# A change to a kernel

A Trainium2 kernel in raw Bass. Each change is traced through the code before it is run; then its result is given, and at the end why.

## The inputs

From the reference program:

~~~python
D_MODEL = 1024
BATCH = 1
SEQ = 1024
DEPTH = 2
DEC_BATCH = 8
DEC_SEQ = 8
PAST_LEN = 1024
PAGE_SIZE = 128
N_MIXERS = 2
N_A = (DEPTH + 1) // 2
N_B = DEPTH // 2
RW_HEAD = 64
RW_HEADS = D_MODEL // RW_HEAD
RW_DECAY_LORA = 64
RW_AAA_LORA = 64
RW_GATE_LORA = 160
RW_GN_EPS = 64e-5
ATT_GROUPS = ((128, 1), (512, 4), (2048, 16))
N_GROUPS = 3
ATT_HEADS = 8
ATT_HEAD_DIM = 64
ATT_WIDTH = ATT_HEADS * ATT_HEAD_DIM
ATT_SCALE = ATT_HEAD_DIM ** -0.5
ROT_DIM = ATT_HEAD_DIM // 4
ROPE_THETA = 500000.0
D_FF = 2816
CONV_W = 3
NORM_EPS = 1e-6
F32 = jnp.float32
kernel_name = 'hybrid_rwkv7_dilated_swa_convffn_step'
_drawn_inputs = setup_inputs
def setup_inputs(seed: int = 0) -> dict:
    key = jax.random.key(seed)
    ks = iter(jax.random.split(key, 64))
    nrm = lambda shape, scale=1.0: jax.random.normal(next(ks), shape, F32) * scale
    D = D_MODEL
    H, N = RW_HEADS, RW_HEAD
    F2 = 2 * D_FF
    wl = [min(w, PAST_LEN) for (w, _) in ATT_GROUPS]
    kvshape = lambda L: (N_B, DEC_BATCH, L, 2, ATT_HEADS, ATT_HEAD_DIM)
    return {
        'x_prompt': nrm((BATCH, SEQ, D)),
        'x_sample': nrm((DEC_BATCH, DEC_SEQ, D)),
        'state_shift': nrm((N_A, DEC_BATCH, D)),
        'state_wkv': nrm((N_A, DEC_BATCH, H, N, N), 0.3),
        'cache_kv_w128': nrm(kvshape(wl[0])),
        'cache_kv_w512': nrm(kvshape(wl[1])),
        'cache_kv_w2048': nrm(kvshape(wl[2])),
        'state_conv': nrm((DEPTH, DEC_BATCH, CONV_W - 1, F2)),
        'norm_g': 1.0 + nrm((DEPTH, 4, D), 0.05),
        'rw_mu': jax.random.uniform(next(ks), (N_A, 6, D), F32),
        'rw_wr': nrm((N_A, D, D), D ** -0.5),
        'rw_wk': nrm((N_A, D, D), D ** -0.5),
        'rw_wv': nrm((N_A, D, D), D ** -0.5),
        'rw_wo': nrm((N_A, D, D), D ** -0.5),
        'rw_w0': nrm((N_A, D), 0.5),
        'rw_w1': nrm((N_A, D, RW_DECAY_LORA), D ** -0.5),
        'rw_w2': nrm((N_A, RW_DECAY_LORA, D), 0.3 * RW_DECAY_LORA ** -0.5),
        'rw_a0': nrm((N_A, D), 0.5),
        'rw_a1': nrm((N_A, D, RW_AAA_LORA), D ** -0.5),
        'rw_a2': nrm((N_A, RW_AAA_LORA, D), 0.3 * RW_AAA_LORA ** -0.5),
        'rw_g1': nrm((N_A, D, RW_GATE_LORA), D ** -0.5),
        'rw_g2': nrm((N_A, RW_GATE_LORA, D), RW_GATE_LORA ** -0.5),
        'rw_kk': 0.85 + nrm((N_A, D), 0.05),
        'rw_ka': 1.0 + nrm((N_A, D), 0.05),
        'rw_rk': nrm((N_A, H, N), 0.1),
        'rw_lnx_g': 1.0 + nrm((N_A, D), 0.05),
        'rw_lnx_b': nrm((N_A, D), 0.02),
        'at_wqkv': nrm((N_B, D, 3 * N_GROUPS * ATT_WIDTH), D ** -0.5),
        'at_wo': nrm((N_B, ATT_WIDTH, D), ATT_WIDTH ** -0.5),
        'ff_wup': nrm((DEPTH, D, F2), D ** -0.5),
        'ff_conv_w': nrm((DEPTH, CONV_W, F2), CONV_W ** -0.5),
        'ff_conv_b': nrm((DEPTH, F2), 0.02),
        'ff_wdown': nrm((DEPTH, D_FF, D), D_FF ** -0.5),
    }
def setup_inputs(seed=0):
    import zlib
    import numpy as np
    out = dict(_drawn_inputs(seed))
    spreads = {}
    factors = {}
    for name, (base, spread) in spreads.items():
        noise = np.random.default_rng([zlib.crc32(name.encode()), seed]).standard_normal(out[name].shape)
        drawn = base * np.exp(spread * noise) if base else spread * noise
        out[name] = __import__('jax').numpy.asarray(drawn.astype(out[name].dtype))
    for name, factor in factors.items():
        out[name] = (out[name] * factor).astype(out[name].dtype)
    return out
~~~

## The kernel

This version passes the check below. Parts that the changes do not touch are left out, as marked.

~~~python
from contextlib import ExitStack
import numpy as np
import concourse.bass as bass
from concourse import mybir
F32 = mybir.dt.float32
ACT = mybir.ActivationFunctionType
ALU = mybir.AluOpType
AX = mybir.AxisListType
D, SEQ, NB, NS = 1024, 1024, 8, 8
P = 128
KT = D // P
T = SEQ + NB * NS
DFF = 2816
FT = DFF // P
PAIRS, HD, C = D // 128, 64, 64
# ... lines 16 to 22 left out
TB = [(0, 384), (384, 384), (768, 320)]
# ... lines 24 to 37 left out
        self.ps = ctx.enter_context(nc.psum_tensor("ps", [P, 8, 512], F32))
# ... lines 39 to 61 left out
def rmsnorm(m, gain, src):
# ... lines 63 to 66 left out
    with ExitStack() as ctx:
# ... lines 68 to 71 left out
        def _(act):
# ... lines 73 to 77 left out
            for b, (t0, n) in enumerate(TB):
                act.activation(rs[:, 0, t0:t0 + n], m.ps[:, b, 0:n], ACT.Sqrt,
                               bias=m.eps[:, 0:1], scale=1.0 / D).then_inc(rooted, 1)
        @block.tensor
        def _(pe):
            for k in range(KT):
                pe.wait_ge(squared, KT * u + k + 1)
                for b, (t0, n) in enumerate(TB):
# ... lines 86 to 89 left out
        def _(dve):
            for b, (t0, n) in enumerate(TB):
# ... lines 92 to 98 left out
def tail(m, a, layer, src, kt, weights, mixed, reload=None):
    nc = m.nc
    PADW = SEQ + 2 + NB * (NS + 2)
    NBLK = len(TB)
# ... lines 103 to 109 left out
    at = {u: n + 1 for n, u in enumerate(ups)}
    with ExitStack() as ctx:
        sem = lambda n: ctx.enter_context(nc.semaphore(f"t{layer}_{n}"))
        wo_first, wo_rest = sem("wo_first"), sem("wo_rest")
        xin = sem("xin") if reload is not None else None
# ... lines 115 to 119 left out
        y_out = sem("y_out") if g_next is None else None
# ... lines 121 to 124 left out
        wot = m.big[:, KT * T:KT * T + KT * kt * P].rearrange("p (n k c) -> p n k c", n=KT, c=P)
# ... lines 126 to 134 left out
        BW = TB[0][1]
# ... lines 136 to 139 left out
        SQ, ACC, TMP = zip(buffers(m.big, 17 * T), buffers(m.tmp, 0))
        ROOT = [[m.small[:, 12 * p + 6 * n:12 * p + 6 * n + 3] for n in range(2)] for p in range(2)]
        RINV = [[m.small[:, 12 * p + 6 * n + 3:12 * p + 6 * n + 6] for n in range(2)] for p in range(2)]
        norms = [2, 2 if g_next is not None else 1]
        subs = lambda b: [(j * P, min(P, TB[b][1] - j * P)) for j in range((TB[b][1] + P - 1) // P)]
# ... lines 145 to 150 left out
        def _(sp):
            sp.dma_start(wot[:, 0], weights[0]).then_inc(wo_first, 16)
            sp.dma_start(wot[:, 1:KT], weights[1:KT].rearrange("n p k c -> p n k c")).then_inc(wo_rest, 16)
            if reload is not None:
# ... lines 155 to 159 left out
            for f in range(FT):
                s = f % 2
                for q in range(2):
                    if f >= 2:
                        sp.wait_ge(up, at[f - 2, q, 2])
# ... lines 165 to 169 left out
            sp.wait_ge(up, at[FT - 2, 1, 2])
            sp.dma_start(wdt[0][:, 0:16, :], a["wdown"][layer, 0, :, 0:16, :]).then_inc(wd_head, 16)
            keep_rows(FT - 2)
            sp.wait_ge(up, at[FT - 1, 0, 2])
            sp.dma_start(wdt[0][:, 16:FT, :], a["wdown"][layer, 0, :, 16:FT, :]).then_inc(wd_last, 16)
            keep_rows(FT - 1)
            sp.wait_ge(up, at[FT - 1, 1, 2])
# ... lines 177 to 181 left out
            if g_next is None:
                for b, (t0, n) in enumerate(TB):
# ... lines 184 to 189 left out
        def _(pe):
# ... lines 191 to 204 left out
            def mixer(b, k):
                u = KT * b + k
                t0, n = TB[b]
# ... lines 208 to 211 left out
                for c in range(kt):
                    mm = pe.matmul(m.ps[:, u % 6, 0:n], wot[:, k, c, :], src[:, c, t0:t0 + n], start=(c == 0), stop=(c == kt - 1))
# ... lines 214 to 225 left out
            def expand(f, q, b):
                t0, n = TB[b]
                pe.wait_ge(wup[f % 2][q], 16 * (f // 2 + 1))
                if f:
                    pe.wait_ge(padded, at[f - 1, q, b])
                elif b < 2:
# ... lines 232 to 248 left out
            for b, (t0, n) in enumerate(TB):
                for k in range(KT):
# ... lines 251 to 254 left out
                    elif u % 2:
# ... lines 256 to 281 left out
        def _(act):
            def square(p, n, b, k, x):
                w = TB[b][1]
                if k == 0:
# ... lines 286 to 289 left out
                    dst = ACC[p][n][:, b % 2 if n == 0 else 0, 0:w]
                else:
# ... lines 292 to 294 left out
                    dst = SQ[p][n][:, slot(n, b, k), 0:w]
                return act.activation(dst, x, ACT.Square)
            def root(p, n, b):
                act.wait_ge(stat, count(p, n, b))
                act.activation(ROOT[p][n], m.ps[:, 6, 0:3], ACT.Sqrt, bias=m.eps[:, 0:1], scale=1.0 / D).then_inc(rooted, 1)
            def take(p, b, k):
                u = KT * b + k
                t0, n = TB[b]
                act.wait_ge(product, NU * p + u + 1)
                out = mixed if p == 0 else m.H
                act.activation(out[:, k, t0:t0 + n], m.ps[:, u % 6, 0:n], ACT.Copy)
                square(p, 0, b, k, m.ps[:, u % 6, 0:n]).then_inc(taken, 1)
            def squares(p, b):
                t0, n = TB[b]
# ... lines 309 to 323 left out
            for s in range(4):
                act.activation(hp[:, s, 0:2], m.ident[:, 0:2], ACT.Copy, scale=0.0)
            for n, (f, q, b) in enumerate(ups):
# ... lines 327 to 330 left out
                t0, w = TB[b]
                row = hp[:, 2 * (f % 2) + q, :]
                if b == 0:
# ... lines 334 to 336 left out
                    act.activation(pview(row)[:, :, 0:2],
                                   vec[:, f % 2, 8 + 16 * q:24 + 16 * q].rearrange("p (b s) -> p b s", b=NB), ACT.Copy)
                act.wait_ge(up, at[f, q, b])
                ps = m.ps[:, 3 * q + b, 0:w]
                if b < 2:
                    act.activation(row[:, 2 + t0:2 + t0 + w], ps, ACT.Copy).then_inc(padded, 1)
                else:
                    act.activation(row[:, 2 + t0:2 + SEQ], ps[:, 0:SEQ - t0], ACT.Copy)
                    act.activation(pview(row)[:, :, 2:2 + NS], ps[:, SEQ - t0:w].rearrange("p (b s) -> p b s", b=NB),
                                   ACT.Copy).then_inc(padded, 1)
# ... lines 347 to 356 left out
        def _(dve):
            def add_up(p, n, b, k):
                w = TB[b][1]
# ... lines 360 to 366 left out
            def residual(p, b, x, gain):
                t0, w = TB[b]
# ... lines 369 to 380 left out
            def normed(p, b, gain):
                t0, w = TB[b]
# ... lines 383 to 412 left out
            for f in range(FT):
                s = f % 2
                gate = hid[:, f, :]
# ... lines 416 to 418 left out
                for q, dst in enumerate((gate, cval)):
                    row = hp[:, 2 * s + q, :]
                    dve.wait_ge(padded, at[f, q, 2])
# ... lines 422 to 426 left out
                    parts = ((dst[:, 0:SEQ], lambda j: row[:, j:j + SEQ]), (sview(dst), lambda j: pview(row)[:, :, j:j + NS]))
# ... lines 428 to 436 left out
                dve.tensor_tensor(gate, gate, cval, ALU.mult).then_inc(hidden, 1)
# ... lines 438 to 440 left out
        def _(pool):
            for p in range(2):
                for b, (t0, w) in enumerate(TB):
                    if (p, b) == (0, 0) and reload is not None:
# ... lines 445 to 452 left out
def rwkv_inputs(m, a, scratch):
# ... lines 454 to 456 left out
    NU = 3 * PAIRS
    with ExitStack() as ctx:
# ... lines 459 to 465 left out
        lora = tiles(m.big, 16 * T, 3, T)
# ... lines 467 to 470 left out
        prev = tiles(m.tmp, KT * L1 + 48, KT, NB)
# ... lines 472 to 474 left out
        def _(sp):
            sp.dma_start(mu, a["mu"]).then_inc(params, 16)
            sp.dma_start(prev, a["shiftT"]).then_inc(params, 16)
# ... lines 478 to 500 left out
        def _(dve):
# ... lines 502 to 504 left out
            for k in range(KT):
# ... lines 506 to 508 left out
                ins = dve.tensor_tensor(xs[:, :, 0], prev[:, k, :], hs[:, :, 0], ALU.subtract)
# ... lines 510 to 518 left out
        def _(pe):
            u = 0
            for j, cols in enumerate(((0, 64), (64, 128), (128, 256), (256, 288))):
# ... lines 522 to 525 left out
                for b, (t0, n) in enumerate(TB):
# ... lines 527 to 535 left out
            for j in range(3):
                with pe.Fori(0, PAIRS // 2) as i:
                    for s in range(2):
                        pe.wait_ge(wload[s], i * 16 + (16 + 64 * j))
                        pe.wait_ge(mixed, 32 + 8 * j)
                        for b, (t0, n) in enumerate(TB):
# ... lines 542 to 548 left out
        def _(act):
            for j, (tile, lo, rows, func) in enumerate(((0, 0, 64, ACT.Tanh), (0, 64, 64, ACT.Copy),
                                                        (1, 0, 128, ACT.Sigmoid), (2, 0, 32, ACT.Sigmoid))):
                for b, (t0, n) in enumerate(TB):
                    act.wait_ge(product, 3 * j + b + 1)
                    act.activation(lora[lo:lo + rows, tile, t0:t0 + n], m.ps[lo:lo + rows, 3 * (j % 2) + b, 0:n],
                                   func).then_inc(copied, 1)
            with act.Fori(0, NU // 2) as i:
                for s in range(2):
                    for b, (t0, n) in enumerate(TB):
                        act.wait_ge(product, i * 6 + (12 + 3 * s + b + 1))
                        act.activation(stage[:, s, t0:t0 + n], m.ps[:, 3 * s + b, 0:n], ACT.Copy).then_inc(copied, 1)
def rwkv_core(m, a, scratch):
    nc = m.nc
    G3 = [(0, 6), (6, 12), (12, NCH)]
# ... lines 564 to 570 stand in the diff
                                                  (i, "x2"), (i, "y2")]
# ... lines 572 to 592 stand in the diff
    def numbered(first, before, after, end):
        order = list(first)
        for i in range(PAIRS):
            order += [(i - 1, n) for n in before if i] + [(i, n) for n in after[0]]
# ... lines 597 to 601 left out
    with ExitStack() as ctx:
        sem = lambda n: ctx.enter_context(nc.semaphore(f"rw_{n}"))
        ld_r = [sem(f"load_r{n}") for n in range(2)]
        consts, zeroed, ld_k, ld_v, ld_w, ld_g, ld_s, out_s = (
            sem(n) for n in ("consts", "zeroed", "load_k", "load_v", "load_lora", "load_gate", "load_state",
                             "state_out"))
        full, outd, outa, yfull, ytaken, am = (
# ... lines 609 to 615 left out
        V, G, Kk, SG, A, LS, EP, EI, B, K = (row(m.big, n) for n in (0, 1, 2, 3, 4, 5, 6, 7, 8, 9))
        YT, SQ = row(m.big, 10), row(m.big, 11)
# ... lines 618 to 622 left out
        lora = tiles(m.big, 16 * T, 3, T)
# ... lines 624 to 637 left out
        lw = small(2 * P).rearrange("p (n j) -> p n j", n=2)
        lg = small(2 * P).rearrange("p (n j) -> p n j", n=2)
        pv = small(8 * PAIRS).rearrange("p (i n) -> p i n", i=PAIRS)
# ... lines 641 to 646 left out
        PW0, PA0, PKK, PKA, PRK, PLG, PLB = range(7)
        col = lambda i, j: pv[:, i, j:j + 1]
        bc = lambda ap, n: ap.unsqueeze(1).broadcast_to([ap.shape[0], n, ap.shape[1]])
        halves = ((0, 64), (64, 128))
        heads = (slice(0, 64), slice(64, 128))
        EVENTS = ("q0", "diff", "rkr", "inv", "ready")
        def prepared(i, event):
            return 5 * i + EVENTS.index(event) + 1
        def bank(i, st, g, c0=0, c1=None):
            n = G3[g][1] - G3[g][0] if c1 is None else c1
# ... lines 657 to 662 stand in the diff
            who, before = TAKEN[i, st]
            eng.wait_ge({"d": outd, "a": outa, "y": ytaken}[who], before + g + 1)
        block = ctx.enter_context(nc.Block())
        @block.sync
        def _(sp):
            def fetch(dst, n, signal):
                sp.dma_start(dst, scratch[n]).then_inc(signal, 16)
            sp.dma_start(lw, a["lw2"][0, :, 0:2, :]).then_inc(ld_w, 16)
            sp.dma_start(pv, a["pv"].rearrange("i p n -> p i n")).then_inc(consts, 16)
            fetch(Kk, PAIRS, ld_k)
            for t, n in ((reset, "c_reset"), (ms, "c_masks"), (two, "c_two"), (bones, "c_bones"),
                         (mean64, "c_mean64"), (rowb, "c_rowb")):
                sp.dma_start(t, a[n]).then_inc(consts, 16)
            for lo, hi in halves:
                sp.dma_start(lm[lo:hi], a["c_level"][lo:hi, :, lo:hi]).then_inc(consts, 16)
            fetch(Rt[0], 0, ld_r[0])
# ... lines 679 to 685 stand in the diff
                    sp.wait_ge(prep_d, prepared(i, "ready"))
                    fetch(Kk, PAIRS + i + 1, ld_k)
                    if i:
# ... lines 689 to 695 stand in the diff
                sp.dma_start(lg, a["lw2"][i, :, 2:4, :]).then_inc(ld_g, 16)
                if i:
                    sp.wait_ge(std, (i - 1) * 17 + 17)
                    sp.dma_start(a["o_state"][i - 1], sout).then_inc(out_s, 16)
                    sp.dma_start(sbc, a["s0c"][i]).then_inc(ld_s, 16)
                if i < LAST:
                    wait_full(sp, i, "vt", 2)
                    fetch(V, 2 * PAIRS + i + 1, ld_v)
            sp.wait_ge(std, LAST * 17 + 17)
            sp.dma_start(a["o_state"][LAST], sout).then_inc(out_s, 16)
            sp.wait_ge(out_s, 16 * PAIRS)
        @block.gpsimd
        def _(pool):
            pool.memset(qm, 0.0).then_inc(zeroed, 1)
            pool.wait_ge(consts, 9 * 16)
            for i in range(PAIRS):
                for g, (c0, c1) in enumerate(G3):
                    wait_taken(pool, i, "at", g)
                    pool.tensor_tensor(AMc[:, c0:c1, :], ATc[:, c0:c1, :], bc(lm[:, 0, :], c1 - c0), ALU.mult).then_inc(am, 1)
                pool.wait_ge(acts, ACTS[i, "U"])
                pool.tensor_tensor(um, bc(Us, NB), rowb.unsqueeze(2).broadcast_to([P, NB, HD]), ALU.mult)
                pool.tensor_tensor(vm, bc(VTc[:, SC, :], NB), rowb.unsqueeze(2).broadcast_to([P, NB, HD]),
# ... lines 718 to 728 stand in the diff
            def roots(j):
                act.wait_ge(small_ps, SUMS[j, "keys"])
                act.activation(rootk, m.ps[:, 6, 0:18], ACT.Sqrt).then_inc(acts, 1)
            def powers(j):
                act.wait_ge(prep_d, prepared(j, "diff"))
                act.activation(EP, LS, ACT.Exp, scale=-DEC)
                act.activation(SG, SG, ACT.Exp, scale=-DEC)
            def inverse_powers(j):
                wait_full(act, j, "bonus", 2)
                act.activation(EI, LS, ACT.Exp, scale=DEC)
                act.drain()
                act.activation(pend[j % 2][:, 0:PC], EP[:, C - 1:SEQ:C], ACT.Copy)
                act.activation(pend[j % 2][:, PC:PC + NB], EP[:, SEQ + NS - 1:T:NS], ACT.Copy).then_inc(acts, 1)
            def out(i, st, dst, scale=1.0):
                for g, (c0, c1) in enumerate(G3):
                    wait_full(act, i, st, g)
                    act.activation(dst[:, c0:c1, :], bank(i, st, g), ACT.Copy, scale=scale).then_inc(outa, 1)
            def take_y(i, g):
                t0, n = TB[g]
                act.wait_ge(yfull, 3 * i + g + 1)
                act.activation(YT[:, t0:t0 + n], flat(i, "Y", g), ACT.Copy).then_inc(ytaken, 1)
            def deviations(i):
                wait_taken(act, i, "mean", 2)
                act.activation(SQ, YT, ACT.Square).then_inc(acts, 1)
            def deviation_roots(i):
# ... lines 754 to 772 stand in the diff
                if i:
                    deviations(i - 1)
                out(i, "bt", BTc)
                if i:
                    deviation_roots(i - 1)
                out(i, "kt", KTc)
                out(i, "vt", VTc)
                act.wait_ge(prep_d, prepared(i, "ready"))
                dst = qm.rearrange("p (b x) -> p b x", x=C + NS)[:, :, 0:NS]
                act.activation(dst, Qt[i % 2][:, SEQ:T].rearrange("p (b s) -> p b s", b=NB), ACT.Copy).then_inc(acts, 1)
                out(i, "qt", QTc)
                if ahead:
                    squares(ahead)
                out(i, "bv", BVc)
# ... lines 787 to 790 left out
                if ahead:
                    inverse_powers(ahead)
                out(i, "G", Gc, scale=-1.0)
                act.wait_ge(small_ps, SUMS[i, "U"])
# ... lines 795 to 810 stand in the diff
        @block.vector
        def _(dve):
            def normal_key(j):
# ... lines 814 to 825 stand in the diff
            def bonus_terms(j):
                dve.wait_ge(ld_r[j % 2], 16 * (j // 2 + 1))
                dve.drain()
                dve.scalar_tensor_tensor(out=EI, in0=Rt[j % 2], scalar=col(j, PRK), in1=Kk, op0=ALU.mult,
# ... lines 830 to 835 left out
            def unit_keys(j):
                for g, (t0, n) in enumerate(TB):
                    wait_full(dve, j, "kn", g)
                    dve.tensor_tensor(Qt[j % 2][:, t0:t0 + n], Qt[j % 2][:, t0:t0 + n], flat(j, "kn", g), ALU.mult).then_inc(outd, 1)
            def bonuses(j):
                dve.wait_ge(ld_v, 16 * (j + 1))
                for g, (t0, n) in enumerate(TB):
                    wait_full(dve, j, "bonus", g)
                    dve.tensor_tensor(BB[j % 2][:, t0:t0 + n], V[:, t0:t0 + n], flat(j, "bonus", g), ALU.mult).then_inc(outd, 1)
            def scale_a(j):
                wait_taken(dve, j, "kn", 2)
                dve.tensor_tensor(A, A, Qt[j % 2], ALU.mult)
# ... lines 848 to 850 left out
            def scale_q(j):
                dve.tensor_tensor(Qt[j % 2], Qt[j % 2], SG, ALU.mult)
            def scale_b(j):
                dve.drain()
                dve.tensor_tensor(B, A, EI, ALU.mult)
# ... lines 856 to 860 left out
            def mask(i, st, which, dst):
                for g, (c0, c1) in enumerate(G3):
                    wait_full(dve, i, st, g)
                    for s0, s1, sampled in split(g):
                        ins = dve.tensor_tensor(dst[:, s0:s1, :], bank(i, st, g, s0 - c0, s1 - c0),
                                                bc(ms[:, which + 2 * sampled, :], s1 - s0), ALU.mult)
                    ins.then_inc(outd, 1)
            def center(i):
                for g, (t0, n) in enumerate(TB):
                    wait_full(dve, i, "mean", g)
                    dve.tensor_tensor(YT[:, t0:t0 + n], YT[:, t0:t0 + n], flat(i, "mean", g), ALU.subtract).then_inc(outd, 1)
# ... lines 872 to 880 left out
            def finish(i):
                for g, (t0, n) in enumerate(TB):
                    wait_full(dve, i, "vn", g)
                    dve.scalar_tensor_tensor(out=YT[:, t0:t0 + n], in0=YT[:, t0:t0 + n], scalar=col(i, PLG), in1=flat(i, "vn", g),
                                             op0=ALU.mult, op1=ALU.mult).then_inc(outd, 1)
                dve.drain()
                dve.scalar_tensor_tensor(out=YT, in0=YT, scalar=col(i, PLB), in1=BB[i % 2], op0=ALU.add, op1=ALU.add)
                wait_taken(dve, i, "g", 2)
                dve.drain()
                dve.tensor_tensor(m.H[:, i, :], YT, G, ALU.mult).then_inc(done, 1)
# ... lines 891 to 894 left out
            def update(i, st, dst):
                for g, (c0, c1) in enumerate(G3):
                    wait_full(dve, i, st, g)
                    dve.tensor_tensor(dst[:, c0:c1, :], dst[:, c0:c1, :], bank(i, st, g), ALU.subtract).then_inc(outd, 1)
# ... lines 899 to 913 left out
            for i in range(PAIRS):
                ahead = i + 1 if i < LAST else None
                mask(i, "at", 0, ATc)
# ... lines 917 to 936 left out
                    dve.tensor_tensor(Xc[:, c0:c1, :], bc(two, c1 - c0), bank(i, "t0", g), ALU.subtract).then_inc(outd, 1)
# ... lines 938 to 991 left out
                for c in range(1, PC):
                    dve.wait_ge(stp, i * 16 + c)
                    dst = Sc[:, c, :] if c < PC - 1 else sout[:, 8, :]
                    dve.scalar_tensor_tensor(out=dst, in0=m.ps[:, 6 + c % 2, 0:HD], scalar=pend[i % 2][:, c:c + 1],
                                             in1=Nc[:, c, :], op0=ALU.mult, op1=ALU.add).then_inc(std, 1)
            center(LAST)
            sample_state(LAST)
            inverse_deviations(LAST)
            finish(LAST)
        @block.tensor
        def _(pe):
            def free(i, st, g):
                if BEFORE[i, st] is not None:
                    wait_taken(pe, *BEFORE[i, st], g)
            def project(i, st, g, parts):
                t0, n = TB[g]
                free(i, st, g)
# ... lines 1009 to 1022 stand in the diff
                    mm = pe.matmul(m.ps[:, bank_, 2 * j:2 * j + 2], src[:, t0:t0 + P], bones[:, 0:P:64], start=True, stop=True)
                mm.then_inc(small_ps, 1)
            def spread(i, st, inv):
                for g in range(3):
                    free(i, st, g)
                    for j in range(3 * g, 3 * g + 3):
                        rows = slice(0, P) if j < 8 else slice(64, P)
                        for h, r in enumerate(heads):
                            mm = pe.matmul(m.ps[r, 3 * SLOT[i, st] + g, (j - 3 * g) * P:(j - 3 * g) * P + (P if j < 8 else 64)],
                                           inv[rows, 2 * j + h:2 * j + h + 1].broadcast_to([P if j < 8 else 64, 64]),
                                           m.ident[rows, rows], start=True, stop=True)
                    mm.then_inc(full, 1)
# ... lines 1035 to 1039 left out
            def key_norms(j):
                pe.wait_ge(prep_d, prepared(j, "inv"))
                spread(j, "kn", invk)
            def bonus(j):
                pe.wait_ge(prep_d, prepared(j, "rkr"))
                for g in range(3):
                    project(j, "bonus", g, [(bones, EI)])
            def means(i):
                for g in range(3):
                    wait_taken(pe, i, "Y", g)
                    project(i, "mean", g, [(mean64, YT)])
# ... lines 1051 to 1056 left out
            def chunks(i, st, parts, before=None, last=NCH):
                for g, (c0, c1) in enumerate(G3):
                    free(i, st, g)
                    if before is not None:
                        before(g)
                    for c in range(c0, min(c1, last)):
                        for q, (lhs, rhs) in enumerate(parts):
                            for r in heads:
                                mm = pe.matmul(m.ps[r, 3 * SLOT[i, st] + g, (c - c0) * C:(c - c0 + 1) * C], lhs[r, c, :],
                                               rhs[r, c, :] if len(rhs.shape) == 3 else rhs[r],
                                               start=(q == 0), stop=(q == len(parts) - 1))
                    mm.then_inc(full, 1)
            def y_part(i, c, lhs, rhs, start, stop, width=(0, C)):
                g = [g for g, (c0, c1) in enumerate(G3) if c0 <= c < c1][0]
                for r in heads:
                    o = (c - G3[g][0]) * C
                    mm = pe.matmul(m.ps[r, 3 * SLOT[i, "Y"] + g, o + width[0]:o + width[1]], lhs[r], rhs[r],
                                   start=start, stop=stop, skip_group_check=True)
                return mm
            pe.wait_ge(consts, 9 * 16)
            for l in range(6):
                for r in heads:
# ... lines 1079 to 1094 stand in the diff
                pe.wait_ge(prep_d, prepared(i, "ready"))
                chunks(i, "at", [(Bc, Qch)])
                chunks(i, "kq", [(Kc, Qch)])
                if i:
# ... lines 1099 to 1101 left out
                chunks(i, "bt", [(Bc, two)])
                if i:
                    var_sums(i - 1)
                chunks(i, "kt", [(Kc, two)])
                chunks(i, "vt", [(Vc, two)])
                if i:
                    var_norms(i - 1)
                chunks(i, "qt", [(Qch, two)])
                chunks(i, "bv", [(KQc, VTc)], lambda g: (wait_taken(pe, i, "vt", g), wait_taken(pe, i, "kq", g)))
# ... lines 1111 to 1113 left out
                for l in range(1, 6):
                    if l == 3 and ahead:
                        key_norms(ahead)
                    if l == 4 and ahead:
                        bonus(ahead)
# ... lines 1119 to 1131 left out
                for b in range(NB):
                    for r in heads:
                        mm = pe.matmul(m.ps[r, 6, 0:C], qm[r, b * C:(b + 1) * C], sbc[r, b, :], start=(b == 0), stop=(b == NB - 1))
                mm.then_inc(small_ps, 1)
                chunks(i, "G", [(Yc, BVc)], lambda g: (wait_taken(pe, i, "bv", g), wait_taken(pe, i, "y5", g)))
                chunks(i, "H", [(Yc, QTc)])
                pe.wait_ge(sampw, i + 1)
                for r in heads:
# ... lines 1140 to 1142 left out
                chunks(i, "N", [(BTc, Gc), (KTc, VTc)], lambda g: wait_taken(pe, i, "G", g))
                chunks(i, "RP", [(Hc, RBc)], None, PC)
                for g, (c0, c1) in enumerate(G3):
                    free(i, "Y", g)
# ... lines 1147 to 1155 left out
                for c in range(1, PC):
                    pe.wait_ge(std, i * 17 + c)
                    for r in heads:
                        mm = pe.matmul(m.ps[r, 6 + c % 2, 0:HD], Ec[r, c, :], Sc[r, c - 1, :], start=True, stop=True)
                    mm.then_inc(stp, 1)
                    if c == 1:
                        wait_taken(pe, i, "RP", 2)
# ... lines 1163 to 1174 stand in the diff
                    for r in heads:
                        mm = pe.matmul(m.ps[r, 6, :], lhs[r, SC, :], rhs[r].rearrange("p b v -> p (b v)"), start=(q == 0), stop=(q == 1))
                mm.then_inc(stp, 1)
            means(LAST)
# ... lines 1179 to 1181 left out
def prompt_attention(m, a, scratch):
    nc = m.nc
    with ExitStack() as ctx:
# ... lines 1185 to 1191 left out
        bt = lambda n, c=1: m.big[:, n * T:(n + c) * T]
        Q, K, V, R = bt(0), bt(1), bt(2), bt(3)
        NMZ = [tiles(m.big, (4 + 3 * g) * T, 3, T) for g in range(3)]
        AO = tiles(m.big, AO_TILE * T, AP_, T)
        Vt = m.big[:, 17 * T:17 * T + 8 * P].rearrange("p (n j) -> p n j", n=8)
        COS, SIN = bt(18), bt(19)
# ... lines 1198 to 1242 left out
        def _(pe):
            pe.sem_inc(proj, 45)
            pe.wait_ge(consts, 64)
            with pe.Fori(0, AP_) as i:
                for g in range(3):
                    def product(s, base, dest):
                        pe.wait_ge(wl[3 * g + s], i * 16 + 16)
                        for b, (t0, n) in enumerate(TB):
# ... lines 1251 to 1256 left out
                    def rotate(n_, src, base):
                        for b, (t0, n) in enumerate(TB):
# ... lines 1259 to 1272 left out
                    for i8 in range(8):
                        for rows, lhs in stationary(V, g, i8):
                            dst = m.ps[rows, 6 + i8 // 4, (i8 % 4) * P:(i8 % 4 + 1) * P]
                            if g < 2:
                                mm = pe.transpose(dst, lhs, m.ident[:, :])
                            else:
                                mm = pe.matmul(dst, lhs, m.ident[:, :], start=True, stop=True)
# ... lines 1280 to 1283 left out
                    def scores(n):
                        if n >= 2:
                            pe.wait_ge(biased, i * 24 + 8 * g + n - 1)
                        for h in range(2):
                            r = slice(64 * h, 64 * h + 64)
                            for q, kt in ((0, before(g, n)), (1, n)):
                                if kt is None:
                                    continue
                                lhs = tok(Q[r], g, n) if g < 2 else R[r, n * P:(n + 1) * P]
                                mm = pe.matmul(m.ps[:, 2 * (n % 2) + h, q * P:(q + 1) * P], lhs, tok(K[r], g, kt),
                                               start=True, stop=True)
                        mm.then_inc(sfull, 1)
                    def turn(n):
# ... lines 1297 to 1299 left out
                        for h in range(2):
                            for q in range(2):
                                if q or before(g, n) is not None:
# ... lines 1303 to 1305 left out
                    def values(n):
# ... lines 1307 to 1311 left out
                        for h in range(2):
                            if b4 is not None:
                                pe.matmul(ps[64 * h:64 * h + 64, 0:P], Vt[:, b4, 64 * h:64 * h + 64], PT[n % 2][:, h, 0, :],
                                          start=True, stop=False)
                            pe.matmul(ps[64 * h:64 * h + 64, 0:P], Vt[:, n, 64 * h:64 * h + 64], PT[n % 2][:, h, 1, :],
                                      start=(b4 is None), stop=True)
# ... lines 1318 to 1330 left out
        def _(act):
            with act.Fori(0, AP_) as i:
                for g in range(3):
                    for s, (dst, base, at) in enumerate(((Q, 0, 3), (K, 3, 6), (V, 0, 15))):
                        for b, (t0, n) in enumerate(TB):
                            act.wait_ge(proj, i * 45 + (45 + 15 * g + at - 3 + b + 1))
                            act.activation(dst[:, t0:t0 + n], m.ps[:, base + b, 0:n], ACT.Copy).then_inc(pta, 1)
                    for q in range(2):
                        act.wait_ge(vfull, i * 6 + 2 * g + q + 1)
                        act.activation(Vt[:, 4 * q:4 * q + 4, :].rearrange("p n j -> p (n j)"), m.ps[:, 6 + q, :],
                                       ACT.Copy).then_inc(vtaken, 1)
                    def exps(n):
                        act.wait_ge(maxed, i * 24 + 8 * g + n + 1)
                        lo = 0 if before(g, n) is not None else P
                        for h in range(2):
                            ins = act.activation(SM[n % 2][:, h, lo:2 * P], SM[n % 2][:, h, lo:2 * P], ACT.Exp,
                                                 bias=nm[:, n, h:h + 1], accum_out=zz[:, n, h:h + 1])
                        ins.then_inc(expd, 1)
                    def take(n):
# ... lines 1350 to 1353 left out
                        lo = 0 if before(g, n) is not None else 1
                        act.activation(PT[n % 2][:, :, lo:2, :], ps[:, :, lo:2, :], ACT.Copy).then_inc(pt, 1)
# ... lines 1356 to 1365 left out
        def _(dve):
            dve.wait_ge(consts, 64)
            dve.nop().then_inc(merged, 1)
            with dve.Fori(0, AP_) as i:
                for g in range(3):
                    for n_, (t, base) in enumerate(((Q, 0), (K, 3))):
                        for b, (t0, n) in enumerate(TB):
# ... lines 1373 to 1383 left out
                    for n in range(10):
                        if n < 8:
                            b4 = before(g, n)
                            lo, k0 = (0, 0) if b4 is not None else (P, 1)
# ... lines 1388 to 1398 left out
                        if n >= 2:
                            dve.wait_ge(nfull, i * 24 + 8 * g + n - 1)
                            src = m.ps[:, 6 + n % 2, 0:3 * P].rearrange("p (c q) -> p c q", c=3)
                            dst = tok(NMZ[g], g, n - 2)
                            if g == 2:
                                src = src.rearrange("p c (r j) -> p c r j", r=2)
                            dve.tensor_copy(dst, src).then_inc(ntaken, 1)
# ... lines 1406 to 1429 left out
def sampled_attention(m, a, scratch):
# ... lines 1431 to 1433 left out
    with ExitStack() as ctx:
# ... lines 1435 to 1442 left out
        kt = [m.big[:, b * w9:(b + 1) * w9].rearrange("p (n k) -> p n k", n=4) for b in range(2)]
# ... lines 1444 to 1454 left out
        def _(sp):
            for n, t in enumerate((q12, k12, v12)):
                sp.dma_start(t.rearrange("p g c t -> p (g c) t"), scratch[n].rearrange("n p t -> p n t")).then_inc(qkv_in, 16)
            with sp.Fori(0, ROUNDS) as i:
                for b in range(2):
                    sp.wait_ge(sfull, i * 1 + 1)
                    sp.dma_start(kt[b], a["kT"][bass.ds(i * 2 + b, 1)].rearrange("a p n k -> p (a n) k")).then_inc(kin[b], 16)
# ... lines 1462 to 1470 left out
        def _(pe):
# ... lines 1472 to 1479 left out
            with pe.Fori(0, ROUNDS) as i:
                pe.wait_ge(qrow, i * 1 + 1)
                for b in range(2):
# ... lines 1483 to 1486 left out
                    jobs = [(0, 0, P, 0, lambda c: kt[b][:, c, 0:P])]
                    for g in range(3):
                        jobs.append((0, P + 64 * g, 64, g, lambda c, g=g: k12[:, g, c, :]))
                    jobs.append((1, 0, 512, 1, lambda c: kt[b][:, c, P:P + 512]))
                    jobs.append((2, 0, 512, 2, lambda c: kt[b][:, c, P + 512:P + 1024]))
# ... lines 1492 to 1515 left out
        def _(act):
            for g in range(3):
                act.wait_ge(vtfull, g + 1)
                act.activation(vs[0:64, g, :], m.ps[0:64, g, :], ACT.Copy).then_inc(vtaken, 1)
            with act.Fori(0, ROUNDS) as i:
                act.wait_ge(maxed, i * 1 + 1)
                act.activation(ss, ss, ACT.Exp, bias=nm, accum_out=zz).then_inc(expd, 1)
                for n, (lo, hi, bank) in enumerate(((0, 4, 3), (4, 8, 4))):
                    act.wait_ge(ptfull, i * 3 + n + 1)
                    act.activation(ptb[:, lo:hi, :].rearrange("p n r -> p (n r)"), m.ps[:, bank, :], ACT.Copy).then_inc(pt, 1)
                act.wait_ge(ptfull, i * 3 + 3)
                act.activation(ptb[:, 8, :], m.ps[:, 5, 0:P], ACT.Copy).then_inc(pt, 1)
                act.activation(ptb[0:64, 9:12, :].rearrange("p n r -> p (n r)"), m.ps[0:64, 5, P:4 * P], ACT.Copy).then_inc(pt, 1)
# ... lines 1529 to 1561 left out
def hybrid_step(nc, a):
    rkv = nc.dram_tensor("rkv_scratch", [3 * PAIRS, P, T], F32, kind="Internal").ap()
# ... lines 1564 to 1580 left out
def _constants():
# ... lines 1582 to 1605 left out
    for d in range(P):
        if e[d] < 8:
            rot[d + 8, d] = -1
        elif e[d] < 16:
# ... lines 1610 to 1621 left out
    sm = np.full((NB // 2, P, 1344), NEG, f)
# ... lines 1623 to 1639 left out
def _rwkv_arrays(inp):
# ... lines 1641 to 1648 left out
    lw2 = np.zeros((PAIRS, P, 4, P), np.float32)
    cut = lambda w: w.reshape(w.shape[0], PAIRS, P).transpose(1, 0, 2)
# ... lines 1651 to 1655 left out
    pv = np.zeros((PAIRS, P, 8), np.float32)
    for j, n in enumerate(("rw_w0", "rw_a0", "rw_kk", "rw_ka", "rw_rk", "rw_lnx_g", "rw_lnx_b")):
        pv[:, :, j] = g(n).reshape(PAIRS, P)
    r["pv"] = pv
    s0 = g("state_wkv").reshape(NB, PAIRS, 2, HD, HD).transpose(1, 2, 4, 0, 3)
    r["s0c"] = np.ascontiguousarray(s0).reshape(PAIRS, P, NB, HD)
    bd = np.zeros((PAIRS, 2, HD, NB, 2, HD), np.float32)
    for h in range(2):
        bd[:, h, :, :, h] = s0[:, h]
    r["s0bd"] = bd.reshape(PAIRS, P, NB, P)
# ... lines 1666 to 1683 left out
    cw, cb, st = (np.asarray(inp[n]) for n in ("ff_conv_w", "ff_conv_b", "state_conv"))
# ... lines 1685 to 1687 left out
    st = st.reshape(2, NB, 2, 2, FT, P)
# ... lines 1689 to 1691 left out
_OUTS = {"o_y": (P, KT, T), "o_shift": (P, KT, 1 + NB), "o_state": (PAIRS, P, 9, HD),
         "o_k": (3 * AP_, P, T), "o_v": (3 * AP_, P, T), "o_conv": (2, 2 * FT, P, 2 + 2 * NB)}
def kernel(**inputs):
# ... lines 1695 to 1707 left out
    st = o["o_state"].reshape(PAIRS, 2, HD, 9, HD).transpose(3, 0, 1, 4, 2).reshape(9, 2 * PAIRS, HD, HD)
# ... lines 1709 to 1716 left out
~~~

## The check

Each version is built for the chip and then run in the instruction-level simulator with its race detector on. The run must end, and the outputs must be finite and agree with the reference within bounds. A version can fail by a data race, a semaphore race, a deadlock, NaN or inf, wrong values, a read of memory that it has not written, or a refusal by the build. The simulator fills memory that was never written with NaN and refuses most reads of bytes that still belong to an earlier tile.

## Change 1, to the kernel above

~~~diff
--- before.py
+++ after.py
@@ -564,7 +564,7 @@
     PC = NCH - 1
     SC = NCH - 1
     LAST = PAIRS - 1
-    PIPE = [(0, "sig"), (0, "a"), (0, "kn"), (0, "bonus"), (1, "sig"), (1, "a")]
+    PIPE = [(0, "sa"), (0, "kn"), (0, "bonus"), (1, "sa")]
     for i in range(PAIRS):
         PIPE += [(i, "at"), (i, "kq")] + ([(i - 1, "mean")] if i else []) + [(i, "rb"), (i, "rk"), (i, "bt"), (i, "kt"), (i, "vt")]
         PIPE += ([(i - 1, "vn")] if i else []) + [(i, "qt"), (i, "bv"), (i, "t0"), (i, "t1"), (i, "x1"), (i, "y1"), (i, "t2"),
@@ -572,21 +572,21 @@
         PIPE += ([(i + 1, "kn")] if i < LAST else []) + [(i, "t3"), (i, "x3"), (i, "y3")]
         PIPE += ([(i + 1, "bonus")] if i < LAST else []) + [(i, "t4"), (i, "x4"), (i, "y4"), (i, "t5"), (i, "y5"), (i, "G"),
                                                             (i, "H"), (i, "E"), (i, "N"), (i, "RP"), (i, "Y")]
-        PIPE += ([(i + 2, "sig"), (i + 2, "a")] if i + 2 < PAIRS else []) + [(i, "g")]
+        PIPE += ([(i + 2, "sa")] if i + 2 < PAIRS else []) + [(i, "g")]
     PIPE += [(LAST, "mean"), (LAST, "vn")]
-    BY_ACT = {"sig", "a", "g", "bt", "kt", "vt", "qt", "bv", "G"}
+    BY_ACT = {"sa", "g", "bt", "kt", "vt", "qt", "bv", "G"}
     SLOT, BEFORE, FULL, TAKEN = {}, {}, {}, {}
     slot, last, counts = 1, {}, {"d": 0, "a": 0, "y": 0, "full": 0}
     for n, (i, st) in enumerate(PIPE):
         prev = PIPE[n - 1][1] if n else None
-        if not (n > 6 and (st == "a" or st == "g" and prev == "a" or st == "at")):
+        if not (st == "g" and prev == "sa" or st == "at"):
             slot = 1 - slot
         SLOT[i, st] = slot
         BEFORE[i, st] = last.get(slot)
         last[slot] = (i, st)
         who = "y" if st == "Y" else "a" if st in BY_ACT else "d"
         TAKEN[i, st] = (who, counts[who])
-        counts[who] += 3
+        counts[who] += 6 if st == "sa" else 3
         if st != "Y":
             FULL[i, st] = counts["full"]
             counts["full"] += 3
@@ -657,6 +657,8 @@
             return m.ps[:, 3 * SLOT[i, st] + g, c0 * C:n * C].rearrange("p (c s) -> p c s", s=C)
         def flat(i, st, g):
             return m.ps[:, 3 * SLOT[i, st] + g, 0:TB[g][1]]
+        def both(i, q):
+            return m.ps[:, 3 * SLOT[i, "sa"] + q % 3, 0:TB[q // 2][1]]
         def wait_full(eng, i, st, g):
             eng.wait_ge(full, FULL[i, st] + g + 1)
         def wait_taken(eng, i, st, g):
@@ -679,7 +681,7 @@
             fetch(V, 2 * PAIRS, ld_v)
             fetch(Rt[1], 1, ld_r[1])
             sp.dma_start(sbc, a["s0c"][0]).then_inc(ld_s, 16)
-            wait_full(sp, 0, "a", 2)
+            wait_full(sp, 0, "sa", 2)
             sp.dma_start(lw, a["lw2"][1, :, 0:2, :]).then_inc(ld_w, 16)
             for i in range(PAIRS):
                 if i < LAST:
@@ -689,7 +691,7 @@
                         sp.wait_ge(yfull, 3 * i)
                         fetch(Rt[(i + 1) % 2], i + 1, ld_r[(i + 1) % 2])
                 if i + 2 < PAIRS:
-                    wait_full(sp, i + 1, "a", 2)
+                    wait_full(sp, i + 1, "sa", 2)
                     sp.dma_start(lw, a["lw2"][i + 2, :, 0:2, :]).then_inc(ld_w, 16)
                 if i:
                     wait_full(sp, i - 1, "g", 2)
@@ -718,11 +720,15 @@
                                    ALU.mult).then_inc(masked, 1)
         @block.scalar
         def _(act):
-            def gate(i, st, dst, bias, g):
+            def gates(i):
+                for g, (t0, n) in enumerate(TB):
+                    wait_full(act, i, "sa", g)
+                    for q, (dst, bias) in enumerate(((SG, PW0), (A, PA0))):
+                        act.activation(dst[:, t0:t0 + n], both(i, 2 * g + q), ACT.Sigmoid, bias=col(i, bias)).then_inc(outa, 1)
+            def out_gate(i, g):
                 t0, n = TB[g]
-                wait_full(act, i, st, g)
-                func, extra = (ACT.Copy, {}) if bias is None else (ACT.Sigmoid, {"bias": col(i, bias)})
-                act.activation(dst[:, t0:t0 + n], flat(i, st, g), func, **extra).then_inc(outa, 1)
+                wait_full(act, i, "g", g)
+                act.activation(G[:, t0:t0 + n], flat(i, "g", g), ACT.Copy).then_inc(outa, 1)
             def squares(j):
                 act.wait_ge(prep_d, prepared(j, "q0"))
                 act.activation(EP, Qt[j % 2], ACT.Square).then_inc(acts, 1)
@@ -754,19 +760,13 @@
                 act.wait_ge(small_ps, SUMS[i, "vars"])
                 act.activation(rootv, m.ps[:, 7, 0:18], ACT.Sqrt, bias=m.eps[:, 1:2], scale=1.0 / HD).then_inc(acts, 1)
             act.wait_ge(consts, 9 * 16)
-            for g in range(3):
-                gate(0, "sig", SG, PW0, g)
-            for g in range(3):
-                gate(0, "a", A, PA0, g)
+            gates(0)
             squares(0)
             roots(0)
             powers(0)
             inverse_powers(0)
             act.wait_ge(prep_d, prepared(0, "ready"))
-            for g in range(3):
-                gate(1, "sig", SG, PW0, g)
-            for g in range(3):
-                gate(1, "a", A, PA0, g)
+            gates(1)
             act.wait_ge(zeroed, 1)
             for i in range(PAIRS):
                 ahead = i + 1 if i < LAST else None
@@ -795,16 +795,14 @@
                 act.activation(Us, m.ps[:, 7, 0:HD], ACT.Copy, scale=-1.0).then_inc(acts, 1)
                 if i + 2 < PAIRS:
                     act.wait_ge(prep_d, prepared(i + 1, "ready"))
-                    for g in range(3):
-                        gate(i + 2, "sig", SG, PW0, g)
-                    for g in range(3):
-                        gate(i + 2, "a", A, PA0, g)
+                    gates(i + 2)
                 if i:
                     act.wait_ge(done, i)
                 take_y(i, 0)
-                for g in range(3):
-                    gate(i, "g", G, None, g)
+                out_gate(i, 0)
+                out_gate(i, 1)
                 take_y(i, 1)
+                out_gate(i, 2)
                 take_y(i, 2)
             deviations(LAST)
             deviation_roots(LAST)
@@ -814,12 +812,12 @@
                 dve.wait_ge(ld_k, 16 * (j + 1))
                 dve.tensor_scalar(Qt[j % 2], Kk, col(j, PKK), None, ALU.mult).then_inc(prep_d, 1)
             def decays(j):
-                wait_taken(dve, j, "sig", 2)
+                wait_taken(dve, j, "sa", 4)
                 dve.tensor_tensor_scan(LS, reset, SG, 0.0, ALU.mult, ALU.add)
                 dve.drain()
                 dve.tensor_tensor(SG, LS, SG, ALU.subtract).then_inc(prep_d, 1)
             def keys(j):
-                wait_taken(dve, j, "a", 2)
+                wait_taken(dve, j, "sa", 5)
                 dve.tensor_scalar(EI, A, -1.0, col(j, PKA), ALU.add, ALU.mult)
                 dve.drain()
                 dve.scalar_tensor_tensor(out=Kk, in0=EI, scalar=1.0, in1=Kk, op0=ALU.add, op1=ALU.mult)
@@ -1009,14 +1007,29 @@
                 for q, (lhs, rhs) in enumerate(parts):
                     mm = pe.matmul(flat(i, st, g), lhs, rhs[:, t0:t0 + n], start=(q == 0), stop=(q == len(parts) - 1))
                 mm.then_inc(full, 1)
-            def decay_gate(i, g):
+            def gates(i, g):
+                t0, n = TB[g]
                 pe.wait_ge(ld_w, 16 * (i + 1))
-                project(i, "sig", g, [(lw[0:64, 0, :], lora[0:64, 0, :])])
-            def key_gate(i, g):
-                project(i, "a", g, [(lw[64:128, 1, :], lora[64:128, 0, :])])
-            def out_gate(i, g):
-                pe.wait_ge(ld_g, 16 * (i + 1))
-                project(i, "g", g, [(lg[:, 0, :], lora[:, 1, :]), (lg[0:32, 1, :], lora[0:32, 2, :])])
+                for q in (2 * g, 2 * g + 1):
+                    if q >= 3:
+                        wait_taken(pe, i, "sa", q - 3)
+                    elif BEFORE[i, "sa"] is not None:
+                        wait_taken(pe, *BEFORE[i, "sa"], q)
+                for c in heads:
+                    for q, r in enumerate(heads):
+                        mm = pe.matmul(both(i, 2 * g + q)[c], lw[r, q, c], lora[r, 0, t0:t0 + n], start=True, stop=True)
+                mm.then_inc(full, 1)
+            def out_gate(i, g, part):
+                t0, n = TB[g]
+                if part == 0:
+                    pe.wait_ge(ld_g, 16 * (i + 1))
+                    if PIPE[PIPE.index((i, "g")) - 1][1] == "sa":
+                        wait_taken(pe, i + 2, "sa", 3 + g)
+                    else:
+                        free(i, "g", g)
+                    pe.matmul(flat(i, "g", g), lg[:, 0, :], lora[:, 1, t0:t0 + n], start=True, stop=False)
+                else:
+                    pe.matmul(flat(i, "g", g), lg[0:32, 1, :], lora[0:32, 2, t0:t0 + n], start=False, stop=True).then_inc(full, 1)
             def sums(src, bank_):
                 for j in range(9):
                     t0 = min(j * P, T - P)
@@ -1079,16 +1092,12 @@
                     mm = pe.matmul(m.ps[r, 7, l * C:(l + 1) * C], lm[r, l, :], two[r], start=True, stop=True)
             mm.then_inc(small_ps, 1)
             for g in range(3):
-                decay_gate(0, g)
-            for g in range(3):
-                key_gate(0, g)
+                gates(0, g)
             key_sums(0)
             key_norms(0)
             bonus(0)
             for g in range(3):
-                decay_gate(1, g)
-            for g in range(3):
-                key_gate(1, g)
+                gates(1, g)
             for i in range(PAIRS):
                 ahead = i + 1 if i < LAST else None
                 Qch, Rch = ch(Qt[i % 2]), ch(Rt[i % 2])
@@ -1163,12 +1172,10 @@
                     mm = y_part(i, c, Sc[:, c - 1, :], Rch[:, c, :], False, True)
                     if c in (5, 11, 15):
                         mm.then_inc(yfull, 1)
-                    if c <= 3 and i + 2 < PAIRS:
-                        decay_gate(i + 2, c - 1)
-                    if 4 <= c <= 6 and i + 2 < PAIRS:
-                        key_gate(i + 2, c - 4)
-                    if 7 <= c <= 9:
-                        out_gate(i, c - 7)
+                    if c in (1, 3, 5) and i + 2 < PAIRS:
+                        gates(i + 2, c // 2)
+                    if c in (7, 8, 9, 11, 12, 13):
+                        out_gate(i, (c - 7) // 2 if c < 10 else (c - 8) // 2, (0, 1, 0, None, 1, 0, 1)[c - 7])
                 pe.wait_ge(std, i * 17 + PC)
                 pe.wait_ge(masked, i + 1)
                 for q, (lhs, rhs) in enumerate(((BTc, um), (KTc, vm))):
~~~

### Trace

1. The diff, in order:
 - PIPE: the stages "sig" and "a" (three tiles each) become one "sa", both in the prologue and at i + 2.
 - BY_ACT and the slot rule change. The guard `n > 6` goes, and "sa" counts 6 on outa.
 - `both(i, q)`: piece q lies in bank 3*SLOT + q % 3, with width TB[q // 2].
 - SP: two waits move from "a" to "sa", tile 2, before lw is reloaded.
 - ACT: `gates` takes six pieces, and `out_gate` copies G.
 - ACT prologue, per-pair gates and order against take_y change.
 - DVE: decays waits for sa 4, keys for sa 5.
 - PE: new `gates` and split `out_gate`.
 - PE prologue uses gates(0), gates(1).
 - PE state chain: gates at c 1, 3, 5; out_gate at c 7, 8, 9, 11, 12, 13.

2. Slots, by hand, starting with slot = 1. sa(0) toggles to 0, kn(0) to 1, bonus(0) to 0, sa(1) to 1. Next is at(0): `if not (st == "g" and prev == "sa" or st == "at")` is false, so it stays in slot 1, banks 3 to 5. Its BEFORE is last[1] = (1, "sa"). kq(0) then gets slot 0, with BEFORE bonus(0). In the old rule at(0) was n = 6, which `n > 6` excluded, so it toggled to slot 0, after sig(1).

3. Counts. TAKEN[0,"sa"] = ("a", 0) and TAKEN[1,"sa"] = ("a", 6), since kn and bonus count on outd. ACT increments outa once per piece, six per sa. FULL stays at three per sa: PE increments full once per g, after both pieces. FULL[0,"sa"] = 0, kn 3, bonus 6, FULL[1,"sa"] = 9, at(0) 12. PE issues in that order.

4. Are the six pieces safe inside sa itself? For slot 1: g = 0 writes pieces 0, 1 to banks 3, 4. g = 1 writes piece 2 to bank 5 and piece 3 to bank 3, after `wait_taken(pe, i, "sa", 0)`, outa >= 7. g = 2 writes piece 4 to bank 4 after outa >= 8, and piece 5 to bank 5 after outa >= 9. Each refill waits for the reader of the same bank. ACT takes piece 2 after full for g = 1, which PE has issued before waiting for it, so no cycle forms.

5. Do the paired matmuls put different row tiles into one bank? In one g, q = 0 uses rows 0:64 with lw[r, 0, c], and q = 1 uses rows 64:128 with lw[r, 1, c]. Their banks are (2g) % 3 and (2g + 1) % 3, always different. The Trainium skill's PSUM page says that two row tiles into one bank collide. A bank that changes row tile, such as bank 3 between pieces 0 and 3, has an ACT read and its increment between. Operands match the old decay and key gates: 64 contraction rows, output columns in two halves. Closed.

6. The first consumer of slot 1 after sa(1) is at(0). `chunks` calls `free(i, st, g)`, which is `wait_taken(pe, *BEFORE[i, st], g)`, that is outa >= 6 + g + 1. The values are 7, 8, 9 for g = 0, 1, 2. These are the takings of pieces 0, 1, 2. The last contents of banks 3, 4, 5 are pieces 3, 4, 5, whose takings are outa 10, 11, 12. Does another wait cover the difference?

7. PE's instructions between gates(1, 2) and the first at(0) matmul: the setup of Qch and Rch emits nothing, then `pe.wait_ge(prep_d, prepared(i, "ready"))`, prep_d >= 5. ACT runs `act.wait_ge(prep_d, prepared(0, "ready"))` before gates(1). The ready event of pair 0 therefore precedes ACT's first read of sa(1) and says nothing about its end. PE already had outa >= 9 from gates(1, 2). Both waits in front of at(0), tile 0, thus pass at once.

8. The overlap in time: ACT finishes piece 2 and raises outa to 9, then starts `act.activation(A[:, 384:768], both(1, 3), ACT.Sigmoid)` from bank 3, full already being met. On outa = 9 PE can finish the g = 2 matmuls and go straight to at(0), writing bank 3 columns 0:384, partitions 0:128. Nothing orders that write after the read of piece 3. For tile 1, bank 4, the gap is wider: ACT must still read piece 4, 320 columns, with only outa >= 8 demanded. Tile 2 and piece 5 in bank 5 are the same. The PSUM page says that a TensorE write beside a ScalarE read of one bank and quadrant is a collision, and that banks need a semaphore guard.

9. Could DVE supply the edge? keys(1) waits for sa 5, but PE's at(0) waits for no event of pair 1. DVE's mask(0, "at") follows PE's write. No edge comes back to PE.

10. Other successors of sa. bonus(0) sits in slot 0 with BEFORE sa(0), and waits outa >= 1, 2, 3. PE also waits for rkr(0), and bonus_terms reads Kk, which keys(0) rewrites after sa 5. The caller's order is in left-out lines, but the data flow points to that order. g(i) after sa(i+2) has its own wait, `wait_taken(pe, i + 2, "sa", 3 + g)`, which names pieces 3, 4, 5 rightly. at(i+1) then follows g in that slot, so its three-count wait is right. Only at(0) follows sa directly.

11. sa(i+2) itself: RP, Y, sa alternate, so BEFORE is RP, three takings by DVE, and pieces 0, 1, 2 wait for tiles 0, 1, 2. Sound.

12. Schedule of out_gate: c = 7 (0, part 0), 8 (0, 1), 9 (1, 0), 11 (1, 1), 12 (2, 0), 13 (2, 1). Each group opens and closes once, and the Y and state matmuls between use other banks. ACT takes y0, g0, g1, y1, g2, y2. Y tile 1 is full at c = 11 and g1 is full right after it, so PE needs none of those takings to reach them. For the last pairs PIPE has no sa before g, and `free` is used. No deadlock shows.

13. lw reload: sa tile 2 full follows all its matmuls, and PE waits for ld_w at 16*(i + 1). decays waits for piece 4, the last SG, and keys for piece 5, the last A. Closed.

14. Weighing: one fault stands, and it is met in the first pair. at(0) reuses banks 3 to 5 on waits for outa 7, 8, 9, while ACT's reads of pieces 3, 4, 5 end at 10, 11, 12. The missing order exists on every schedule; wrong A or SG values for pair 1 would only be a later effect. The forecast is a data race in PSUM between PE and ACT.

Verdict before the run: it fails with a data race (chance of passing: 5 in 100).

### Result

The version failed with a data race.

~~~text
PsumBankConflict: PSUM bank conflict (core 0): PE WRITE(ps) and the earlier Activation READ(ps) both use PSUM bank 3, partitions 0-31, and nothing orders them: the earlier instruction is Activation instruction #112 and engine PE is only synchronized with Activation instructions through #111.
Prior Instruction I-999 : ACT Activation out=[dt.float32@sb_big_set+4736:[[23936, 128], [1, 384]]] in=[dt.float32@ps_set+1536:[[4096, 128], [1, 384]], dt.float32@sb_tmp_set+2833:[[5216, 128], [1, 1]], 1, 0] func=ActivationFunctionType.Sigmoid  update:S[rw_act_out]++1
Current Instruction I-3651 :  PE Matmult wait:S[rw_act_out]>=7 out=[dt.float32@ps_set+1536:[[4096, 64], [1, 64]]] in=[dt.float32@sb_x_set+2176:[[8704, 64], [1, 64]], dt.float32@sb_big_set+8704:[[23936, 64], [1, 64]]] start_tensor_calc=True stop_tensor_calc=True tile_size=(64, 64) tile_position=(0, 0) 
~~~

## Trying a fix

Step 6 found this fault. PE's `rw_act_out` >= 7 is at(0), tile 0, naming piece 0 of sa(1). Activation #112 reads piece 3 from bank 3 and raises outa to 10. `free` must name pieces 3 to 5 wherever the predecessor is "sa".

~~~diff
--- before.py
+++ after.py
@@ -1001,5 +1001,5 @@
             def free(i, st, g):
                 if BEFORE[i, st] is not None:
-                    wait_taken(pe, *BEFORE[i, st], g)
+                    wait_taken(pe, *BEFORE[i, st], g + 3 if BEFORE[i, st][1] == "sa" else g)
             def project(i, st, g, parts):
                 t0, n = TB[g]
~~~

at(0) now waits for outa 10, 11 and 12, the last readers of banks 3, 4 and 5. bonus(0) waits for 4, 5 and 6. ACT reaches those counts using tiles PE has already filled and ready(0), so no cycle appears. No count or slot changes. The remaining risk is a second fault in the split out_gate or in left-out lines, which the first race would have hidden. Chance of passing: 87 in 100.

The patched version passed the check.

The run confirms, in the simulator only and not on a chip, that waits for outa 10, 11 and 12 close the race at at(0). The patch cures the fault and keeps all of change 1. It gives up only the unsafe overlap of at(0) with the last reads of sa(1). bonus(0) now asks for 4, 5 and 6, which its wait for rkr(0) likely implies already. A wait by PE for outa >= 12 placed before `chunks(i, "at", [(Bc, Qch)])` for pair 0 would also order at(0).

## Why change 1 failed

The deciding rule is on the Trainium skill's PSUM page: a TensorE write and a ScalarE read of one bank and quadrant need an order. Before the change "sig" and "a" held three pieces each, one per bank, so g + 1 named the last reader. By that page an overlap on a chip raises `PSUM_COLLISION` and the reader mostly gets wrong data; no chip run is shown.

The trace in hindsight. The forecast of the trace was right, and steps 6 to 8 decided it. One sentence is too wide as written: step 10's closing "Only at(0) follows sa directly" holds only among the "at" stages, since bonus(0) and most g(i) also have "sa" as BEFORE, as the same step says. Its treatment of bonus(0), with waits 1, 2, 3, rested on left-out lines for the order of DVE calls. PE issues bonus(0) before at(0), and the failing run reported nothing on its writes, so in the simulator the shorter wait together with the other waits was enough. The pass of the patched version supports the closures of the refill, out_gate and lw steps in the simulator only.

To carry over. When a stage is changed to refill its PSUM banks within itself, recompute for every later user of those banks which increment marks the last reader, since an index by tile then names the first filling. Follow the BEFORE entries through the prologue as well as the steady loop.
